# A change to a kernel

A Trainium2 kernel in raw Bass. Each change is traced through the code before it is run; then its result is given, and at the end why.

## The inputs

From the reference program:

~~~python
D_MODEL = 1024
BATCH = 1
SEQ = 256
DEPTH = 2
HEAD_DIM = 64
MIX_HEADS = D_MODEL // HEAD_DIM
A_HEADS = MIX_HEADS // 2
B_HEADS = MIX_HEADS - A_HEADS
C_HEADS = MIX_HEADS
C_KV_HEADS = max(1, C_HEADS // 8)
A_WIDTH = A_HEADS * HEAD_DIM
B_WIDTH = B_HEADS * HEAD_DIM
C_WIDTH = C_HEADS * HEAD_DIM
C_KV_WIDTH = C_KV_HEADS * HEAD_DIM
EVEN_IN = 4 * A_WIDTH + 4 * B_WIDTH
ODD_IN = 2 * C_WIDTH + 2 * C_KV_WIDTH
DILATED_PAIRS = ((128, 1), (512, 4), (2048, 16))
MOBA_BLOCK = 256
MOBA_TOPK = 3
MOBA_QCHUNK = 32
C_WINDOW = 128
BAND_BLOCK = 128
ROPE_THETA = 10000.0
NORM_EPS = 1e-6
NEG_INF = -1e30
N_EVEN = (DEPTH + 1) // 2
N_ODD = DEPTH // 2
kernel_name = "hybrid_dilated_moba_swa_sink_trunk"
_drawn_inputs = setup_inputs
def setup_inputs(seed: int = 0) -> dict:
    key = jax.random.key(seed)
    ks = jax.random.split(key, 16)
    def normal(k, shape, scale):
        return jax.random.normal(k, shape, jnp.float32) * scale
    def gain(k, shape):
        return 1.0 + 0.05 * jax.random.normal(k, shape, jnp.float32)
    return {
        'x': normal(ks[0], (BATCH, SEQ, D_MODEL), 1.0),
        'norm_even': gain(ks[1], (N_EVEN, D_MODEL)),
        'w_in_even': normal(ks[2], (N_EVEN, D_MODEL, EVEN_IN), D_MODEL ** -0.5),
        'w_out_even': normal(ks[3], (N_EVEN, A_WIDTH + B_WIDTH, D_MODEL), (A_WIDTH + B_WIDTH) ** -0.5),
        'qnorm_a': gain(ks[4], (N_EVEN, HEAD_DIM)),
        'knorm_a': gain(ks[5], (N_EVEN, HEAD_DIM)),
        'qnorm_b': gain(ks[6], (N_EVEN, HEAD_DIM)),
        'knorm_b': gain(ks[7], (N_EVEN, HEAD_DIM)),
        'norm_odd': gain(ks[8], (N_ODD, D_MODEL)),
        'w_in_odd': normal(ks[9], (N_ODD, D_MODEL, ODD_IN), D_MODEL ** -0.5),
        'w_out_odd': normal(ks[10], (N_ODD, C_WIDTH, D_MODEL), C_WIDTH ** -0.5),
        'qnorm_c': gain(ks[11], (N_ODD, HEAD_DIM)),
        'knorm_c': gain(ks[12], (N_ODD, HEAD_DIM)),
        'sinks_c': normal(ks[13], (N_ODD, C_HEADS), 1.0),
    }
def setup_inputs(seed=0):
    import zlib
    import numpy as np
    out = dict(_drawn_inputs(seed))
    spreads = {}
    factors = {'norm_even': 4.13,
     'qnorm_a': 8.0,
     'knorm_a': 8.0,
     'qnorm_b': 8.0,
     'knorm_b': 8.0,
     'norm_odd': 5.367,
     'qnorm_c': 8.0,
     'knorm_c': 8.0,
     'sinks_c': 20.188}
    for name, (base, spread) in spreads.items():
        noise = np.random.default_rng([zlib.crc32(name.encode()), seed]).standard_normal(out[name].shape)
        drawn = base * np.exp(spread * noise) if base else spread * noise
        out[name] = __import__('jax').numpy.asarray(drawn.astype(out[name].dtype))
    for name, factor in factors.items():
        out[name] = (out[name] * factor).astype(out[name].dtype)
    return out
~~~

## The kernel

This version passes the check below. Parts that the changes do not touch are left out, as marked.

~~~python
from contextlib import ExitStack
import numpy as np
import concourse.bass as bass
from concourse import mybir
F32 = mybir.dt.float32
F32R = mybir.dt.float32r
ALU = mybir.AluOpType
ACT = mybir.ActivationFunctionType
AX_X = mybir.AxisListType.X
P = 128
S = 256
T = S // P
D = 1024
K = D // P
HD = 64
HA = 8
HC = 16
NCOL = 512
CH = NCOL // HD
VW = HD + 1
EPS = 1e-6
NEG = -1e30
BIG = 3e38
ROPE_THETA = 10000.0
WINDOW = 128
CHUNKS = ([(n, NCOL) for n in ("qA", "kA", "vA", "qB", "kB", "vB", "zA", "zB", "o0", "o1")]
          + [("kvC", 256)] + [(n, NCOL) for n in ("qC0", "qC1", "zC0", "zC1", "p0", "p1")])
CHUNK = {n: i for i, (n, _) in enumerate(CHUNKS)}
PIECE = 1024
KPP = [PIECE // w for _, w in CHUNKS]
PIECES = [K // kpp for kpp in KPP]
FIRST_PIECE = [sum(PIECES[:i]) for i in range(len(CHUNKS))]
N_PIECES = sum(PIECES)
PER_DMA = 2
N_DMAS = N_PIECES // PER_DMA
RAW = 3
RING = 9
UNITS = [(c, t) for c in ("qA", "kA", "vA", "qB", "kB", "vB", "zA", "zB") for t in range(T)]
# ... lines 39 to 42 left out
UNIT = {u: i for i, u in enumerate(UNITS)}
def is_out(u):
    return UNITS[u][0][0] in "op"
QK = [u for u, (c, _) in enumerate(UNITS) if c[0] in "qk"]
ZU = [u for u, (c, _) in enumerate(UNITS) if c[0] == "z"]
VU = [u for u, (c, _) in enumerate(UNITS) if c[0] == "v"]
STAGED = [u for u in range(len(UNITS)) if u in QK or u in ZU]
PROJ = [u for u in range(len(UNITS)) if not is_out(u)]
OUTS = [u for u in range(len(UNITS)) if is_out(u)]
PARTS = {"q": 2, "k": 2, "v": 2, "z": 2, "o": 2, "p": 2, "kvC": 1, "qC0": 2, "qC1": 4, "zC0": 4, "zC1": 4}
SLOTS = []
for _u, (_c, _t) in enumerate(UNITS):
    _n = PARTS[_c] if _c in PARTS else PARTS[_c[0]]
    if _c in ("o0", "p0") and _t == 0:
        SLOTS += [(_u + j, i, _n) for i in range(_n) for j in range(2)]
    elif not (_c in ("o1", "p1") and _t == 0):
        SLOTS += [(_u, i, _n) for i in range(_n)]
N_SLOTS = len(SLOTS)
BEGIN = {u: min(n for n, s in enumerate(SLOTS) if s[0] == u) for u in range(len(UNITS))}
END = {u: max(n for n, s in enumerate(SLOTS) if s[0] == u) for u in range(len(UNITS))}
def end(chunk, t):
    return END[UNIT[chunk, t]]
STEPS = [("A", h) for h in range(HA)] + [("B", h) for h in range(HA)] + [("C", h) for h in range(HC)]
N_STEPS = len(STEPS)
SCORE_SLOTS = [end("kA", 1) + d for d in (4, 5, 7, 8, 10, 11, 13, 14)]
SCORE_SLOTS += [end("kB", 1) + 4 + d for d in range(HA)]
SCORE_SLOTS += [end("qC0", 1) + 6 + d for d in range(HC)]
TURN_SLOTS = [n + (2 if STEPS[s][0] == "C" else 1) for s, n in enumerate(SCORE_SLOTS)]
STEP_AT = {n: s for s, n in enumerate(SCORE_SLOTS)}
PROBS_AT = {n: s for s, n in enumerate(TURN_SLOTS)}
VALUE_AT = {n + 1: s for s, n in enumerate(TURN_SLOTS)}
assert len(STEP_AT) == len(PROBS_AT) == N_STEPS
PROBS = 3
TURN_AT = {}
for _i, _u in enumerate(QK):
    TURN_AT.setdefault(END[_u] + (5 if UNITS[_u] == ("qC0", 1) else 3), []).append(_i)
BATCHES = [(phase, t, half) for phase in range(4) for t in range(T) for half in range(2)]
BATCH = {b: i for i, b in enumerate(BATCHES)}
BATCH_AT = {0: [(0, 0, 0), (0, 0, 1)], 1: [(0, 1, 0), (0, 1, 1)],
            end("zB", 0) + 1: [(1, 0, 0)],
            end("zB", 1) + 3: [(1, 0, 1)], end("zB", 1) + 4: [(1, 1, 0), (1, 1, 1)],
            BEGIN[UNIT["o1", 1]]: [(2, 0, 0), (2, 0, 1)],
# ... lines 85 to 87 left out
BATCH_AT = {n: [BATCH[b] for b in bs] for n, bs in BATCH_AT.items()}
GATE_AT = {BEGIN[UNIT["zB", 0]]: [(0, 0, 0)], BEGIN[UNIT["zB", 0]] + 1: [(0, 1, 0)],
# ... lines 90 to 92 left out
GATES = [g for n in sorted(GATE_AT) for g in GATE_AT[n]]
JOBS = []
for _n in range(N_SLOTS):
# ... lines 96 to 98 left out
JOB = {j: i for i, j in enumerate(JOBS)}
def last_use(piece):
    c = max(i for i in range(len(CHUNKS)) if FIRST_PIECE[i] <= piece)
    return max(UNIT[CHUNKS[c][0], t] for t in range(T))
def split_slots():
    out = {-1: list(range(5))}
    p = 5
    for n in range(N_SLOTS):
        out[n] = []
        while p < N_PIECES and (p < RING or END[last_use(p - RING)] < n):
            c = max(i for i in range(len(CHUNKS)) if FIRST_PIECE[i] <= p)
            use = min(BEGIN[UNIT[CHUNKS[c][0], t]] for t in range(T))
            if len(out[n]) >= (1 if use > n + 2 else 2):
                break
            out[n].append(p)
            p += 1
    assert p == N_PIECES
    return out
SPLIT_AT = split_slots()
def bass_hybrid_dilated_moba_swa_sink_trunk(nc, x_d, w_d, gains_d, heads_d, cos_d, sin_d, masks_d, sinks_d, out_d):
    with ExitStack() as ctx:
        def sb(name, shape, dt=F32):
            return ctx.enter_context(nc.sbuf_tensor(name, shape, dt))
        def pb(name):
            return ctx.enter_context(nc.psum_tensor(name, [P, 512], F32))
        def sem(name):
            return ctx.enter_context(nc.semaphore(name))
        x_sb = sb("x_sb", [P, T, D])
        gains = sb("gains", [P, D])
        head_g = sb("head_g", [P, 2, 6, HD])
        cos_sb = sb("cos_sb", [P, T, HD])
        sin_sb = sb("sin_sb", [P, T, HD])
# ... lines 131 to 134 left out
        sinks = sb("sinks", [P, HC])
        neg_sinks = sb("neg_sinks", [P, HC])
        ident = sb("ident", [P, P])
        minus_half = sb("minus_half", [P, CH])
        raw = sb("raw", [P, RAW, PER_DMA, PIECE])
        w_hi = sb("w_hi", [P, RING, PIECE], F32R)
        w_lo = sb("w_lo", [P, RING, PIECE], F32R)
        a_hi = sb("a_hi", [P, K, S], F32R)
        a_lo = sb("a_lo", [P, K, S], F32R)
        act_src = sb("act_src", [P, T, D])
# ... lines 145 to 169 left out
        sc = [pb(f"sc{i}") for i in range(2)]
        tp = [pb(f"tp{i}") for i in range(2)]
        ob = [pb(f"ob{i}") for i in range(2)]
        x_in = [sem(f"x_in{t}") for t in range(T)]
        gain_in = [sem(f"gain_in{i}") for i in range(2)]
        gain_done = sem("gain_done")
        heads_in = sem("heads_in")
        tables_in = sem("tables_in")
        masks_in = sem("masks_in")
        first_in = sem("first_in")
        raw_in = [sem(f"raw_in{i}") for i in range(RAW)]
        hi_done = sem("hi_done")
        lo_done = sem("lo_done")
        const_done = sem("const_done")
        gp_chain = sem("gp_chain")
        dve_chain = sem("dve_chain")
        sumsq_done = sem("sumsq_done")
        rstd_done = sem("rstd_done")
        normed = sem("normed")
        turned = sem("turned")
        a_hi_done = sem("a_hi_done")
        a_lo_done = sem("a_lo_done")
        proj_done = sem("proj_done")
        out_added = sem("out_added")
# ... lines 194 to 209 left out
        sink_done = sem("sink_done")
        gated = sem("gated")
        stored = sem("stored")
        y_flat = y[:].rearrange("p t h d -> p (t h d)")
        block = ctx.enter_context(nc.Block())
        def parts_of(name):
            c = CHUNK[name]
            return CHUNKS[c][1], KPP[c], FIRST_PIECE[c]
        def probs_in_sbuf(eng, s):
            if s < HA:
                eng.wait_ge(probs_counted, s + 1)
            else:
                eng.wait_ge(probs_copied, s - HA + 1)
        def bank_free(eng, j):
            if j >= 2:
                kind, i = JOBS[j - 2]
                if kind == "turn":
                    eng.wait_ge(qk_ready, i + 1)
                elif kind == "probs":
                    probs_in_sbuf(eng, i)
                else:
                    eng.wait_ge(a_lo_done, i + 1)
        def query_scale(mixer, h, t):
            col = {"A": 0, "B": 2, "C": 4 + 2 * (h // CH)}[mixer] + t
            return r_qry[:, col, h % CH:h % CH + 1]
        def q_of(mixer, h):
            side = HD * (h % 2)
            return qk_t[side:side + HD, {"A": 0, "B": 8, "C": 0}[mixer] + h // 2, :]
# ... lines 238 to 246 left out
        SCORES_NEED = {"A": QK.index(UNIT["kA", 1]), "B": QK.index(UNIT["kB", 1]),
                       "C0": QK.index(UNIT["qC0", 1]), "C1": QK.index(UNIT["qC1", 1])}
        @block.sync
        def _(sp):
            sp.dma_start(y_flat[0:1, 0:D], gains_d[:, 0:D]).then_inc(gain_in[0], 16)
            sp.dma_start(x_sb[:, 0, :], x_d[0:P, :]).then_inc(x_in[0], 16)
            sp.dma_start(raw[:, 0, 0, :], w_d[0, :, 0:PIECE]).then_inc(first_in, 16)
            sp.dma_start(x_sb[:, 1, :], x_d[P:S, :]).then_inc(x_in[1], 16)
            sp.dma_start(raw[:, 0, 1, :], w_d[0, :, PIECE:2 * PIECE]).then_inc(raw_in[0], 16)
            for d in range(1, N_DMAS):
                if d >= RAW:
                    sp.wait_ge(lo_done, PER_DMA * (d - RAW + 1))
                sp.dma_start(raw[:, d % RAW, :, :].rearrange("p a n -> p (a n)"),
                             w_d[d, :, :]).then_inc(raw_in[d % RAW], 16)
                if d == 1:
                    sp.dma_start(y_flat[0:1, D:D + 12 * HD], heads_d).then_inc(heads_in, 16)
                    sp.dma_start(cos_sb[:], cos_d.rearrange("(t p) n -> p t n", p=P)).then_inc(tables_in, 16)
                    sp.dma_start(sin_sb[:], sin_d.rearrange("(t p) n -> p t n", p=P)).then_inc(tables_in, 16)
                if d == 3:
                    sp.dma_start(masks[:], masks_d[:, 0:6 * P].rearrange("p (m n) -> p m n", m=3)
                                 ).then_inc(masks_in, 16)
                    sp.dma_start(count_t[:], masks_d[:, 6 * P:9 * P]).then_inc(masks_in, 16)
                    sp.dma_start(sinks[:], sinks_d.to_broadcast([P, HC])).then_inc(masks_in, 16)
                if d == 4:
                    sp.wait_ge(normed, 4)
                    sp.dma_start(gains[:], gains_d[:, D:2 * D].to_broadcast([P, D])).then_inc(gain_in[1], 16)
            for i, u in enumerate(OUTS[4:]):
                name, t = UNITS[u]
                c = int(name[1]) * NCOL
                sp.wait_ge(out_added, 4 + i + 1)
                sp.dma_start(out_d[t * P:(t + 1) * P, c:c + NCOL], x_sb[:, t, c:c + NCOL]).then_inc(stored, 16)
            sp.wait_ge(stored, 16 * 4)
        @block.gpsimd
        def _(pool):
            steps = [0]
            def chain(ins):
                steps[0] += 1
                ins.then_inc(gp_chain, 1)
                pool.wait_ge(gp_chain, steps[0])
            chain(nc.gpsimd.memset(minus_half[:], -0.5))
            chain(nc.gpsimd.memset(ident[:], 0.0))
            pool.wait_ge(gain_in[0], 16)
            nc.gpsimd.partition_broadcast(gains[:], y_flat[0:1, 0:D], P).then_inc(gain_done, 1)
            nc.gpsimd.affine_select(out=ident[:], in_=ident[:], compare_op=ALU.not_equal, fill=1.0, base=0,
                                    pattern=[[-1, P]], channel_multiplier=1).then_inc(const_done, 1)
            for v in (va, vb, vc):
                nc.gpsimd.memset(v[:, :, :, HD:VW], 2.0).then_inc(const_done, 1)
            def row_norm(i):
                pool.wait_ge(sumsq_done, 2 * (i + 1))
                chain(nc.gpsimd.tensor_tensor(ms[:, i:i + 1], ssq[:, i, 0:1], ssq[:, i, 1:2], ALU.add))
                chain(nc.gpsimd.tensor_scalar(ms[:, i:i + 1], ms[:, i:i + 1], 1.0 / D, EPS, ALU.mult, ALU.add))
                chain(nc.gpsimd.tensor_tensor(rstd[:, i:i + 1], ms[:, i:i + 1], minus_half[:, 0:1], ALU.pow))
                nc.gpsimd.tensor_scalar(half_rstd[:, i:i + 1], rstd[:, i:i + 1], 0.5, None,
                                        ALU.mult).then_inc(rstd_done, 1)
            def head_norm(i):
                u = QK[i]
                name, t = UNITS[u]
                n = 2 if name == "kvC" else CH
                pool.wait_ge(msq_done, i + 1)
                if i >= 2:
                    pool.wait_ge(rotated, i - 1)
                    pool.wait_ge(qk_rstd, i - 1)
                chain(nc.gpsimd.tensor_scalar(r_tmp[:, i % 2, 0:n], msq[:, i % 2, 0:n], 1.0 / HD, EPS,
                                              ALU.mult, ALU.add))
                if name[0] == "k":
                    nc.gpsimd.tensor_tensor(r_key[:, i % 2, 0:n], r_tmp[:, i % 2, 0:n], minus_half[:, 0:n],
                                            ALU.pow).then_inc(qk_rstd, 1)
                else:
                    col = {"qA": 0, "qB": 2, "qC0": 4, "qC1": 6}[name] + t
                    chain(nc.gpsimd.tensor_tensor(r_qry[:, col, :], r_tmp[:, i % 2, :], minus_half[:], ALU.pow))
                    nc.gpsimd.tensor_scalar(r_qry[:, col, :], r_qry[:, col, :], -float(HD) ** -0.5, None,
                                            ALU.mult).then_inc(qk_rstd, 1)
            row_norm(0)
            row_norm(1)
            pool.wait_ge(heads_in, 16)
            chain(nc.gpsimd.partition_broadcast(head_g[:].rearrange("p a b n -> p (a b n)"),
                                                y_flat[0:1, D:D + 12 * HD], P))
            pool.wait_ge(tables_in, 32)
            for t in range(T):
                for dst, src, g in ((rope_c, cos_sb, 0), (rope_s, sin_sb, 1)):
                    nc.gpsimd.tensor_tensor(dst[:, t, :, :], head_g[:, g, :, :],
                                            src[:, t:t + 1, :].to_broadcast([P, 6, HD]),
                                            ALU.mult).then_inc(const_done, 1)
            qk_end = {}
            for i, u in enumerate(QK):
                qk_end.setdefault(END[u] + 1, []).append(i)
            for n in range(N_SLOTS):
                for i in qk_end.get(n, []):
                    head_norm(i)
                for t in range(T):
                    if n == END[UNIT["o1", t]] + 1:
                        row_norm(2 + t)
        @block.scalar
        def _(act):
            def sum_squares(i, half):
                t = i % 2
                if half == 0 and i < 2:
                    act.wait_ge(x_in[t], 16)
                n = 2 * i + half
                if n >= 1:
                    act.wait_ge(sumsq_done, n)
                if i >= 2:
                    act.wait_ge(head_copied, HC)
                nc.scalar.activation(ob[0][:], x_sb[:, t, half * NCOL:(half + 1) * NCOL], ACT.Square,
                                     accum_out=ssq[:, i, half:half + 1]).then_inc(sumsq_done, 1)
            def split_hi(p):
                d = p // PER_DMA
                if p == 0:
                    act.wait_ge(first_in, 16)
                else:
                    act.wait_ge(raw_in[d % RAW], 16 * (d // RAW + 1))
                if p >= RING:
                    act.wait_ge(proj_done, last_use(p - RING) + 1)
                nc.scalar.activation(w_hi[:, p % RING, :], raw[:, d % RAW, p % PER_DMA, :],
                                     ACT.Copy).then_inc(hi_done, 1)
            def batch_hi(b):
                phase, t, half = BATCHES[b]
                act.wait_ge(turned, b + 1)
                if phase > 0:
                    before = {1: UNIT["zB", t], 2: UNIT["o1", t], 3: UNIT["zC1", t]}[phase]
                    act.wait_ge(proj_done, before + 1)
                nc.scalar.activation(a_hi[:, 4 * half:4 * half + 4, t * P:(t + 1) * P],
                                     tp[JOB["batch", b] % 2][:].rearrange("p (k n) -> p k n", k=4),
                                     ACT.Copy).then_inc(a_hi_done, 1)
            def read_unit(u):
                name, t = UNITS[u]
                act.wait_ge(proj_done, u + 1)
                bank = acc[u % 2]
                row = 2 * int(u > UNIT["o1", 1]) + t
                act.wait_ge(rstd_done, row + 1)
                scale, half_scale = rstd[:, row:row + 1], half_rstd[:, row:row + 1]
                if u in STAGED:
                    e = STAGED.index(u)
                    if e >= 2:
                        former = STAGED[e - 2]
                        if former in QK:
                            act.wait_ge(rotated, QK.index(former) + 1)
                        else:
                            act.wait_ge(silu_done, ZU.index(former) + 1)
                    width = 2 * HD if name == "kvC" else NCOL
                    nc.scalar.activation(stage[:, e % 2, 0:width], bank[:, 0:width], ACT.Copy, scale=scale)
                    if name == "kvC":
                        nc.scalar.activation(vc[:, t, :, 0:HD],
                                             bank[:, width:2 * width].rearrange("p (h d) -> p h d", h=2),
                                             ACT.Copy, scale=scale).then_inc(v_ready, 1)
                    fn, scale = (ACT.Tanh, half_scale) if name[0] == "z" else (ACT.Square, scale)
                    nc.scalar.activation(stage2[:, e % 2, 0:width], bank[:, 0:width], fn,
                                         scale=scale).then_inc(staged, 1)
                else:
                    v = va if name == "vA" else vb
                    nc.scalar.activation(v[:, t, :, 0:HD], bank[:].rearrange("p (h d) -> p h d", h=HA),
                                         ACT.Copy, scale=scale).then_inc(v_ready, 1)
            def copy_turned(i):
                name, t = UNITS[QK[i]]
                act.wait_ge(qk_turned, i + 1)
                cols = slice(t * P, (t + 1) * P)
                bank = tp[JOB["turn", i] % 2]
                if name == "kvC":
                    nc.scalar.activation(kc_t[:, cols], bank[:, 0:P], ACT.Copy).then_inc(qk_ready, 1)
                else:
                    at = {"qA": 0, "kA": 4, "qB": 8, "kB": 12, "qC0": 0, "qC1": 4}[name]
                    if name[1] == "C":
                        act.wait_ge(scores_done, HA)
                    nc.scalar.activation(qk_t[:, at:at + 4, cols], bank[:].rearrange("p (k n) -> p k n", k=4),
                                         ACT.Copy).then_inc(qk_ready, 1)
# ... lines 412 to 421 left out
            def copy_probs(s):
                act.wait_ge(probs_turned, s + 1)
                if s >= 2:
                    act.wait_ge(head_done, s - 1)
                nc.scalar.activation(probs_t[:, s % 2, :], tp[JOB["probs", s] % 2][:, 0:3 * P],
                                     ACT.Copy).then_inc(probs_copied, 1)
            assert SPLIT_AT[-1] == [0, 1, 2, 3, 4]
            batch_hi(0)
            batch_hi(1)
            split_hi(0)
            split_hi(1)
            batch_hi(2)
            batch_hi(3)
            split_hi(2)
            for t in range(T):
                sum_squares(t, 0)
                sum_squares(t, 1)
            split_hi(3)
            split_hi(4)
            for n in range(N_SLOTS):
                for i in TURN_AT.get(n, []):
                    copy_turned(i)
                if n in PROBS_AT and PROBS_AT[n] >= HA:
                    copy_probs(PROBS_AT[n])
                for b in BATCH_AT.get(n, []):
                    if b >= 4:
                        batch_hi(b)
                for u in range(len(UNITS)):
                    if n == END[u] + 1 and not is_out(u):
                        read_unit(u)
                if n in STEP_AT:
# ... lines 453 to 461 left out
        def _(pe):
            def project(n):
# ... lines 464 to 468 left out
                if part == 0:
                    if u >= 2:
# ... lines 471 to 474 left out
                        else:
                            pe.wait_ge(v_ready, VU.index(u - 2) + 1)
                for k in range(K * part // parts, K * (part + 1) // parts):
                    p = first + k // kpp
                    if k % 4 == 0:
                        pe.wait_ge(a_lo_done, BATCH[phase, t, k // 4] + 1)
                    if k % kpp == 0 or k == K * part // parts:
                        pe.wait_ge(lo_done, p + 1)
                    cols = slice((k % kpp) * width, (k % kpp + 1) * width)
                    hi, lo = w_hi[:, p % RING, cols], w_lo[:, p % RING, cols]
# ... lines 485 to 526 left out
                last.then_inc(qk_turned, 1)
            def turn_batch(b):
                phase, t, half = BATCHES[b]
                if phase in (0, 2):
                    pe.wait_ge(normed, 2 * phase + 2 * t + half + 1)
                else:
                    pe.wait_ge(gated, GATES.index((phase // 2, t, half)) + 1)
                bank_free(pe, JOB["batch", b])
                for j in range(4):
                    c = half * NCOL + j * P
                    last = nc.tensor.transpose(tp[JOB["batch", b] % 2][:, j * P:(j + 1) * P],
                                               act_src[:, t, c:c + P], ident[:])
                last.then_inc(turned, 1)
            pe.wait_ge(const_done, 4)
            for n in range(N_SLOTS):
                for i in TURN_AT.get(n, []):
# ... lines 543 to 553 left out
        def _(dve):
            steps = [0]
            def chain(ins):
                steps[0] += 1
                ins.then_inc(dve_chain, 1)
                dve.wait_ge(dve_chain, steps[0])
            def split_lo(p):
                dve.wait_ge(hi_done, p + 1)
                nc.vector.tensor_tensor(w_lo[:, p % RING, :], raw[:, p // PER_DMA % RAW, p % PER_DMA, :],
                                        w_hi[:, p % RING, :].bitcast(F32), ALU.subtract).then_inc(lo_done, 1)
            def apply_gain(layer, t, half):
                cols = slice(half * NCOL, (half + 1) * NCOL)
                if layer == 0:
                    dve.wait_ge(gain_done, 1)
                    dve.wait_ge(x_in[t], 16)
                else:
                    dve.wait_ge(gain_in[1], 16)
                    dve.wait_ge(out_added, 2 * t + half + 1)
                    dve.wait_ge(turned, BATCH[1, t, 1] + 1)
                nc.vector.tensor_tensor(act_src[:, t, cols], x_sb[:, t, cols], gains[:, cols],
                                        ALU.mult).then_inc(normed, 1)
            def batch_lo(b):
                _, t, half = BATCHES[b]
                dve.wait_ge(a_hi_done, b + 1)
                cols = slice(t * P, (t + 1) * P)
                nc.vector.tensor_tensor(a_lo[:, 4 * half:4 * half + 4, cols],
                                        tp[JOB["batch", b] % 2][:].rearrange("p (k n) -> p k n", k=4),
                                        a_hi[:, 4 * half:4 * half + 4, cols].bitcast(F32),
                                        ALU.subtract).then_inc(a_lo_done, 1)
            def rotate(u):
                name, t = UNITS[u]
                i, e = QK.index(u), STAGED.index(u)
# ... lines 586 to 589 left out
                if i >= 2:
                    dve.wait_ge(qk_rstd, i - 1)
                    dve.wait_ge(qk_turned, i - 1)
                if i == 0:
                    dve.wait_ge(const_done, 8)
                nc.vector.tensor_reduce(msq[:, i % 2, 0:n],
                                        stage2[:, e % 2, 0:w].rearrange("p (h d) -> p h d", h=n),
                                        AX_X, ALU.add).then_inc(msq_done, 1)
# ... lines 598 to 617 left out
            def silu(u):
                name, t = UNITS[u]
                e, half = STAGED.index(u), ["zA", "zB", "zC0", "zC1"].index(name) % 2
                dve.wait_ge(staged, e + 1)
                dve.wait_ge(turned, BATCH[0 if name in ("zA", "zB") else 2, t, 1] + 1)
                nc.vector.scalar_tensor_tensor(out=act_src[:, t, half * NCOL:(half + 1) * NCOL],
                                               in0=stage2[:, e % 2, :], scalar=1.0, in1=stage[:, e % 2, :],
                                               op0=ALU.add, op1=ALU.mult).then_inc(silu_done, 1)
            def gate(layer, t, half):
                heads = slice(half * CH, (half + 1) * CH)
                dve.wait_ge(head_copied, HC * layer + CH * (half + 1))
                dve.wait_ge(silu_done, ZU.index(UNIT[[["zA", "zB"], ["zC0", "zC1"]][layer][half], t]) + 1)
                g = act_src[:, t, half * NCOL:(half + 1) * NCOL].rearrange("p (h d) -> p h d", h=CH)
                nc.vector.tensor_tensor(g, g, y[:, t, heads, 0:HD], ALU.mult).then_inc(gated, 1)
            def mask(s):
                mixer, h = STEPS[s]
                c = s if s < HC else s - HC
                m = masks[:, "ABC".index(mixer), :]
                need = mixer if mixer != "C" else f"C{h // CH}"
                dve.wait_ge(scores_done, s + 1)
                dve.wait_ge(qk_rstd, SCORES_NEED[need] + 1)
                if s >= PROBS:
                    dve.wait_ge(probs_turned, s - PROBS + 1)
                first = BIG if mixer != "C" else neg_sinks[:, h:h + 1]
                for t, cols, mk in ((0, slice(0, P), m[:, P:2 * P]), (1, slice(P, 3 * P), m)):
                    last = nc.vector.tensor_tensor_reduce(out=probs[:, s % PROBS, cols], in0=sc[s % 2][:, cols], in1=mk,
                                                          scale=query_scale(mixer, h, t), scalar=first,
                                                          op0=ALU.add, op1=ALU.min, accum_out=neg_m[:, c, t:t + 1])
                last.then_inc(masked, 1)
# ... lines 647 to 653 left out
            def copy_head(s):
                c = s if s < HC else s - HC
                o = ob[s % 2][:, 0:2 * VW].rearrange("p (t d) -> p t d", t=T)
                dve.wait_ge(head_done, s + 1)
                if s == 0:
                    dve.wait_ge(const_done, 8)
                if s >= HC:
                    dve.wait_ge(gated, 4)
                    dve.wait_ge(sink_done, c + 1)
# ... lines 663 to 670 left out
            def add_residual(u):
                name, t = UNITS[u]
                c = int(name[1]) * NCOL
                dve.wait_ge(proj_done, u + 1)
                if name[0] == "p":
                    dve.wait_ge(normed, 8)
                nc.vector.tensor_tensor(x_sb[:, t, c:c + NCOL], x_sb[:, t, c:c + NCOL], acc[u % 2][:],
                                        ALU.add).then_inc(out_added, 1)
            apply_gain(0, 0, 0)
            apply_gain(0, 0, 1)
            batch_lo(0)
            batch_lo(1)
            split_lo(0)
            apply_gain(0, 1, 0)
            split_lo(1)
            apply_gain(0, 1, 1)
            batch_lo(2)
            batch_lo(3)
            for p in (2, 3, 4):
                split_lo(p)
            dve.wait_ge(masks_in, 48)
            chain(nc.vector.tensor_scalar(neg_sinks[:], sinks[:], -1.0, None, ALU.mult))
            for n in range(N_SLOTS):
                if n in STEP_AT:
                    mask(STEP_AT[n])
# ... lines 696 to 700 left out
                    if not (n == END[UNIT["zC1", 1]] + 1 and t == 1):
                        gate(layer, t, half)
                for b in BATCH_AT.get(n, []):
                    if b >= 4:
                        batch_lo(b)
                for u in range(len(UNITS)):
                    if n == END[u] + 1:
# ... lines 708 to 710 left out
                            silu(u)
                        elif is_out(u):
                            add_residual(u)
                            if UNITS[u][0][0] == "o":
                                apply_gain(1, UNITS[u][1], int(UNITS[u][0][1]))
                if n == END[UNIT["zC1", 1]] + 1:
                    gate(1, 1, 1)
                for p in SPLIT_AT[n]:
# ... lines 719 to 724 left out
    cols = (heads[:, None] * HD + np.arange(HD)[None, :]).reshape(-1)
# ... lines 726 to 733 left out
        half = slice(i * NCOL, (i + 1) * NCOL)
# ... lines 735 to 751 left out
    return (np.concatenate([cos, cos], axis=1).astype(np.float32),
            np.concatenate([-sin, sin], axis=1).astype(np.float32), np.ascontiguousarray(m))
def kernel(**inputs):
# ... lines 755 to 761 left out
    arrays = {
        "x": a["x"][0],
        "w": w,
        "gains": np.concatenate([a["norm_even"][0], a["norm_odd"][0]])[None, :],
        "heads": np.concatenate(g + swapped)[None, :],
        "cos": cos,
        "sin": sin,
# ... lines 769 to 773 left out
    args = [nc.dram_tensor(f"in_{k}", v.shape, mybir.dt.from_np(v.dtype), kind="ExternalInput").ap()
            for k, v in arrays.items()]
    out = nc.dram_tensor("out", (S, D), F32, kind="ExternalOutput").ap()
# ... lines 777 to 780 left out
~~~

## The check

Each version is built for the chip and then run in the instruction-level simulator with its race detector on. The run must end, and the outputs must be finite and agree with the reference within bounds. A version can fail by a data race, a semaphore race, a deadlock, NaN or inf, wrong values, a read of memory that it has not written, or a refusal by the build. The simulator fills memory that was never written with NaN and refuses most reads of bytes that still belong to an earlier tile.

## Change 1, to the kernel above

~~~diff
--- before.py
+++ after.py
@@ -47,9 +47,8 @@
 ZU = [u for u, (c, _) in enumerate(UNITS) if c[0] == "z"]
 VU = [u for u, (c, _) in enumerate(UNITS) if c[0] == "v"]
 STAGED = [u for u in range(len(UNITS)) if u in QK or u in ZU]
-PROJ = [u for u in range(len(UNITS)) if not is_out(u)]
 OUTS = [u for u in range(len(UNITS)) if is_out(u)]
-PARTS = {"q": 2, "k": 2, "v": 2, "z": 2, "o": 2, "p": 2, "kvC": 1, "qC0": 2, "qC1": 4, "zC0": 4, "zC1": 4}
+PARTS = {"qA": 4, "q": 2, "k": 2, "v": 2, "z": 2, "o": 2, "p": 2, "kvC": 1, "qC0": 2, "qC1": 4, "zC0": 4, "zC1": 4}
 SLOTS = []
 for _u, (_c, _t) in enumerate(UNITS):
     _n = PARTS[_c] if _c in PARTS else PARTS[_c[0]]
@@ -75,10 +74,11 @@
 PROBS = 3
 TURN_AT = {}
 for _i, _u in enumerate(QK):
-    TURN_AT.setdefault(END[_u] + (5 if UNITS[_u] == ("qC0", 1) else 3), []).append(_i)
+    _n = END[_u] + 5 if UNITS[_u] == ("qC0", 1) else BEGIN[_u + 2] if _u < UNIT["qB", 0] else END[_u] + 3
+    TURN_AT.setdefault(_n, []).append(_i)
 BATCHES = [(phase, t, half) for phase in range(4) for t in range(T) for half in range(2)]
 BATCH = {b: i for i, b in enumerate(BATCHES)}
-BATCH_AT = {0: [(0, 0, 0), (0, 0, 1)], 1: [(0, 1, 0), (0, 1, 1)],
+BATCH_AT = {0: [(0, 0, 0), (0, 0, 1)], 3: [(0, 1, 0), (0, 1, 1)],
             end("zB", 0) + 1: [(1, 0, 0)],
             end("zB", 1) + 3: [(1, 0, 1)], end("zB", 1) + 4: [(1, 1, 0), (1, 1, 1)],
             BEGIN[UNIT["o1", 1]]: [(2, 0, 0), (2, 0, 1)],
@@ -100,12 +100,13 @@
 def last_use(piece):
     c = max(i for i in range(len(CHUNKS)) if FIRST_PIECE[i] <= piece)
     return max(UNIT[CHUNKS[c][0], t] for t in range(T))
+BATCH1_AT = 3
 def split_slots():
-    out = {-1: list(range(5))}
-    p = 5
+    out = {-1: list(range(4))}
+    p = 4
     for n in range(N_SLOTS):
         out[n] = []
-        while p < N_PIECES and (p < RING or END[last_use(p - RING)] < n):
+        while n > BATCH1_AT and p < N_PIECES and (p < RING or END[last_use(p - RING)] < n):
             c = max(i for i in range(len(CHUNKS)) if FIRST_PIECE[i] <= p)
             use = min(BEGIN[UNIT[CHUNKS[c][0], t]] for t in range(T))
             if len(out[n]) >= (1 if use > n + 2 else 2):
@@ -124,7 +125,8 @@
         def sem(name):
             return ctx.enter_context(nc.semaphore(name))
         x_sb = sb("x_sb", [P, T, D])
-        gains = sb("gains", [P, D])
+        gains = sb("gains", [P, 2, K])
+        head_row = sb("head_row", [1, 12 * HD])
         head_g = sb("head_g", [P, 2, 6, HD])
         cos_sb = sb("cos_sb", [P, T, HD])
         sin_sb = sb("sin_sb", [P, T, HD])
@@ -170,13 +172,12 @@
         sc = [pb(f"sc{i}") for i in range(2)]
         tp = [pb(f"tp{i}") for i in range(2)]
         ob = [pb(f"ob{i}") for i in range(2)]
-        x_in = [sem(f"x_in{t}") for t in range(T)]
-        gain_in = [sem(f"gain_in{i}") for i in range(2)]
-        gain_done = sem("gain_done")
+        x_in = [sem(f"x_in{i}") for i in range(2 * T)]
+        gain_in = sem("gain_in")
         heads_in = sem("heads_in")
         tables_in = sem("tables_in")
         masks_in = sem("masks_in")
-        first_in = sem("first_in")
+        early_in = [sem(f"early_in{i}") for i in range(2)]
         raw_in = [sem(f"raw_in{i}") for i in range(RAW)]
         hi_done = sem("hi_done")
         lo_done = sem("lo_done")
@@ -185,7 +186,6 @@
         dve_chain = sem("dve_chain")
         sumsq_done = sem("sumsq_done")
         rstd_done = sem("rstd_done")
-        normed = sem("normed")
         turned = sem("turned")
         a_hi_done = sem("a_hi_done")
         a_lo_done = sem("a_lo_done")
@@ -210,7 +210,6 @@
         sink_done = sem("sink_done")
         gated = sem("gated")
         stored = sem("stored")
-        y_flat = y[:].rearrange("p t h d -> p (t h d)")
         block = ctx.enter_context(nc.Block())
         def parts_of(name):
             c = CHUNK[name]
@@ -228,7 +227,7 @@
                 elif kind == "probs":
                     probs_in_sbuf(eng, i)
                 else:
-                    eng.wait_ge(a_lo_done, i + 1)
+                    eng.wait_ge(a_lo_done, 4 * (i + 1))
         def query_scale(mixer, h, t):
             col = {"A": 0, "B": 2, "C": 4 + 2 * (h // CH)}[mixer] + t
             return r_qry[:, col, h % CH:h % CH + 1]
@@ -248,28 +247,27 @@
                        "C0": QK.index(UNIT["qC0", 1]), "C1": QK.index(UNIT["qC1", 1])}
         @block.sync
         def _(sp):
-            sp.dma_start(y_flat[0:1, 0:D], gains_d[:, 0:D]).then_inc(gain_in[0], 16)
-            sp.dma_start(x_sb[:, 0, :], x_d[0:P, :]).then_inc(x_in[0], 16)
-            sp.dma_start(raw[:, 0, 0, :], w_d[0, :, 0:PIECE]).then_inc(first_in, 16)
-            sp.dma_start(x_sb[:, 1, :], x_d[P:S, :]).then_inc(x_in[1], 16)
-            sp.dma_start(raw[:, 0, 1, :], w_d[0, :, PIECE:2 * PIECE]).then_inc(raw_in[0], 16)
-            for d in range(1, N_DMAS):
+            sp.dma_start(x_sb[:, 0, 0:NCOL], x_d[0:P, 0:NCOL]).then_inc(x_in[0], 16)
+            sp.dma_start(x_sb[:, 0, NCOL:D], x_d[0:P, NCOL:D]).then_inc(x_in[1], 16)
+            sp.dma_start(gains[:], gains_d.rearrange("p (l k) -> p l k", l=2)).then_inc(gain_in, 16)
+            for d in range(2):
+                sp.dma_start(raw[:, d, 0, :], w_d[d, :, 0:PIECE]).then_inc(early_in[d], 16)
+                sp.dma_start(raw[:, d, 1, :], w_d[d, :, PIECE:2 * PIECE]).then_inc(raw_in[d], 16)
+            sp.dma_start(head_row[:], heads_d).then_inc(heads_in, 16)
+            sp.dma_start(x_sb[:, 1, 0:NCOL], x_d[P:S, 0:NCOL]).then_inc(x_in[2], 16)
+            sp.dma_start(x_sb[:, 1, NCOL:D], x_d[P:S, NCOL:D]).then_inc(x_in[3], 16)
+            sp.dma_start(cos_sb[:], cos_d.rearrange("(t p) n -> p t n", p=P)).then_inc(tables_in, 16)
+            sp.dma_start(sin_sb[:], sin_d.rearrange("(t p) n -> p t n", p=P)).then_inc(tables_in, 16)
+            for d in range(2, N_DMAS):
                 if d >= RAW:
                     sp.wait_ge(lo_done, PER_DMA * (d - RAW + 1))
                 sp.dma_start(raw[:, d % RAW, :, :].rearrange("p a n -> p (a n)"),
                              w_d[d, :, :]).then_inc(raw_in[d % RAW], 16)
-                if d == 1:
-                    sp.dma_start(y_flat[0:1, D:D + 12 * HD], heads_d).then_inc(heads_in, 16)
-                    sp.dma_start(cos_sb[:], cos_d.rearrange("(t p) n -> p t n", p=P)).then_inc(tables_in, 16)
-                    sp.dma_start(sin_sb[:], sin_d.rearrange("(t p) n -> p t n", p=P)).then_inc(tables_in, 16)
-                if d == 3:
+                if d == 4:
                     sp.dma_start(masks[:], masks_d[:, 0:6 * P].rearrange("p (m n) -> p m n", m=3)
                                  ).then_inc(masks_in, 16)
                     sp.dma_start(count_t[:], masks_d[:, 6 * P:9 * P]).then_inc(masks_in, 16)
                     sp.dma_start(sinks[:], sinks_d.to_broadcast([P, HC])).then_inc(masks_in, 16)
-                if d == 4:
-                    sp.wait_ge(normed, 4)
-                    sp.dma_start(gains[:], gains_d[:, D:2 * D].to_broadcast([P, D])).then_inc(gain_in[1], 16)
             for i, u in enumerate(OUTS[4:]):
                 name, t = UNITS[u]
                 c = int(name[1]) * NCOL
@@ -285,8 +283,6 @@
                 pool.wait_ge(gp_chain, steps[0])
             chain(nc.gpsimd.memset(minus_half[:], -0.5))
             chain(nc.gpsimd.memset(ident[:], 0.0))
-            pool.wait_ge(gain_in[0], 16)
-            nc.gpsimd.partition_broadcast(gains[:], y_flat[0:1, 0:D], P).then_inc(gain_done, 1)
             nc.gpsimd.affine_select(out=ident[:], in_=ident[:], compare_op=ALU.not_equal, fill=1.0, base=0,
                                     pattern=[[-1, P]], channel_multiplier=1).then_inc(const_done, 1)
             for v in (va, vb, vc):
@@ -316,17 +312,19 @@
                     chain(nc.gpsimd.tensor_tensor(r_qry[:, col, :], r_tmp[:, i % 2, :], minus_half[:], ALU.pow))
                     nc.gpsimd.tensor_scalar(r_qry[:, col, :], r_qry[:, col, :], -float(HD) ** -0.5, None,
                                             ALU.mult).then_inc(qk_rstd, 1)
+            pool.wait_ge(heads_in, 16)
+            chain(nc.gpsimd.partition_broadcast(head_g[:].rearrange("p a b n -> p (a b n)"), head_row[:], P))
             row_norm(0)
-            row_norm(1)
-            pool.wait_ge(heads_in, 16)
-            chain(nc.gpsimd.partition_broadcast(head_g[:].rearrange("p a b n -> p (a b n)"),
-                                                y_flat[0:1, D:D + 12 * HD], P))
             pool.wait_ge(tables_in, 32)
             for t in range(T):
                 for dst, src, g in ((rope_c, cos_sb, 0), (rope_s, sin_sb, 1)):
                     nc.gpsimd.tensor_tensor(dst[:, t, :, :], head_g[:, g, :, :],
                                             src[:, t:t + 1, :].to_broadcast([P, 6, HD]),
                                             ALU.mult).then_inc(const_done, 1)
+                if t == 0:
+                    row_norm(1)
+            pool.wait_ge(masks_in, 48)
+            nc.gpsimd.tensor_scalar(neg_sinks[:], sinks[:], -1.0, None, ALU.mult).then_inc(const_done, 1)
             qk_end = {}
             for i, u in enumerate(QK):
                 qk_end.setdefault(END[u] + 1, []).append(i)
@@ -340,8 +338,8 @@
         def _(act):
             def sum_squares(i, half):
                 t = i % 2
-                if half == 0 and i < 2:
-                    act.wait_ge(x_in[t], 16)
+                if i < 2:
+                    act.wait_ge(x_in[2 * t + half], 16)
                 n = 2 * i + half
                 if n >= 1:
                     act.wait_ge(sumsq_done, n)
@@ -351,8 +349,8 @@
                                      accum_out=ssq[:, i, half:half + 1]).then_inc(sumsq_done, 1)
             def split_hi(p):
                 d = p // PER_DMA
-                if p == 0:
-                    act.wait_ge(first_in, 16)
+                if p in (0, 2):
+                    act.wait_ge(early_in[d], 16)
                 else:
                     act.wait_ge(raw_in[d % RAW], 16 * (d // RAW + 1))
                 if p >= RING:
@@ -365,9 +363,18 @@
                 if phase > 0:
                     before = {1: UNIT["zB", t], 2: UNIT["o1", t], 3: UNIT["zC1", t]}[phase]
                     act.wait_ge(proj_done, before + 1)
-                nc.scalar.activation(a_hi[:, 4 * half:4 * half + 4, t * P:(t + 1) * P],
-                                     tp[JOB["batch", b] % 2][:].rearrange("p (k n) -> p k n", k=4),
-                                     ACT.Copy).then_inc(a_hi_done, 1)
+                bank, cols = tp[JOB["batch", b] % 2], slice(t * P, (t + 1) * P)
+                if phase in (0, 2):
+                    if b == 0:
+                        act.wait_ge(gain_in, 16)
+                    for j in range(4):
+                        k = 4 * half + j
+                        nc.scalar.activation(a_hi[:, k, cols], bank[:, j * P:(j + 1) * P], ACT.Copy,
+                                             scale=gains[:, phase // 2, k:k + 1]).then_inc(a_hi_done, 1)
+                else:
+                    nc.scalar.activation(a_hi[:, 4 * half:4 * half + 4, cols],
+                                         bank[:].rearrange("p (k n) -> p k n", k=4),
+                                         ACT.Copy).then_inc(a_hi_done, 4)
             def read_unit(u):
                 name, t = UNITS[u]
                 act.wait_ge(proj_done, u + 1)
@@ -425,27 +432,26 @@
                     act.wait_ge(head_done, s - 1)
                 nc.scalar.activation(probs_t[:, s % 2, :], tp[JOB["probs", s] % 2][:, 0:3 * P],
                                      ACT.Copy).then_inc(probs_copied, 1)
-            assert SPLIT_AT[-1] == [0, 1, 2, 3, 4]
+            assert SPLIT_AT[-1] == [0, 1, 2, 3]
             batch_hi(0)
             batch_hi(1)
             split_hi(0)
             split_hi(1)
-            batch_hi(2)
-            batch_hi(3)
+            sum_squares(0, 0)
+            sum_squares(0, 1)
             split_hi(2)
-            for t in range(T):
-                sum_squares(t, 0)
-                sum_squares(t, 1)
             split_hi(3)
-            split_hi(4)
             for n in range(N_SLOTS):
                 for i in TURN_AT.get(n, []):
                     copy_turned(i)
                 if n in PROBS_AT and PROBS_AT[n] >= HA:
                     copy_probs(PROBS_AT[n])
                 for b in BATCH_AT.get(n, []):
-                    if b >= 4:
+                    if b >= 2:
                         batch_hi(b)
+                if n == BATCH1_AT:
+                    sum_squares(1, 0)
+                    sum_squares(1, 1)
                 for u in range(len(UNITS)):
                     if n == END[u] + 1 and not is_out(u):
                         read_unit(u)
@@ -476,8 +482,8 @@
                             pe.wait_ge(v_ready, VU.index(u - 2) + 1)
                 for k in range(K * part // parts, K * (part + 1) // parts):
                     p = first + k // kpp
-                    if k % 4 == 0:
-                        pe.wait_ge(a_lo_done, BATCH[phase, t, k // 4] + 1)
+                    if k % 4 == 0 or phase in (0, 2):
+                        pe.wait_ge(a_lo_done, 4 * BATCH[phase, t, k // 4] + (k % 4 + 1 if phase in (0, 2) else 4))
                     if k % kpp == 0 or k == K * part // parts:
                         pe.wait_ge(lo_done, p + 1)
                     cols = slice((k % kpp) * width, (k % kpp + 1) * width)
@@ -527,15 +533,18 @@
                 last.then_inc(qk_turned, 1)
             def turn_batch(b):
                 phase, t, half = BATCHES[b]
-                if phase in (0, 2):
-                    pe.wait_ge(normed, 2 * phase + 2 * t + half + 1)
+                src = x_sb if phase in (0, 2) else act_src
+                if phase == 0:
+                    pe.wait_ge(x_in[2 * t + half], 16)
+                elif phase == 2:
+                    pe.wait_ge(out_added, 2 * t + half + 1)
                 else:
                     pe.wait_ge(gated, GATES.index((phase // 2, t, half)) + 1)
                 bank_free(pe, JOB["batch", b])
                 for j in range(4):
                     c = half * NCOL + j * P
                     last = nc.tensor.transpose(tp[JOB["batch", b] % 2][:, j * P:(j + 1) * P],
-                                               act_src[:, t, c:c + P], ident[:])
+                                               src[:, t, c:c + P], ident[:])
                 last.then_inc(turned, 1)
             pe.wait_ge(const_done, 4)
             for n in range(N_SLOTS):
@@ -561,25 +570,23 @@
                 dve.wait_ge(hi_done, p + 1)
                 nc.vector.tensor_tensor(w_lo[:, p % RING, :], raw[:, p // PER_DMA % RAW, p % PER_DMA, :],
                                         w_hi[:, p % RING, :].bitcast(F32), ALU.subtract).then_inc(lo_done, 1)
-            def apply_gain(layer, t, half):
-                cols = slice(half * NCOL, (half + 1) * NCOL)
-                if layer == 0:
-                    dve.wait_ge(gain_done, 1)
-                    dve.wait_ge(x_in[t], 16)
-                else:
-                    dve.wait_ge(gain_in[1], 16)
-                    dve.wait_ge(out_added, 2 * t + half + 1)
-                    dve.wait_ge(turned, BATCH[1, t, 1] + 1)
-                nc.vector.tensor_tensor(act_src[:, t, cols], x_sb[:, t, cols], gains[:, cols],
-                                        ALU.mult).then_inc(normed, 1)
             def batch_lo(b):
-                _, t, half = BATCHES[b]
-                dve.wait_ge(a_hi_done, b + 1)
-                cols = slice(t * P, (t + 1) * P)
-                nc.vector.tensor_tensor(a_lo[:, 4 * half:4 * half + 4, cols],
-                                        tp[JOB["batch", b] % 2][:].rearrange("p (k n) -> p k n", k=4),
-                                        a_hi[:, 4 * half:4 * half + 4, cols].bitcast(F32),
-                                        ALU.subtract).then_inc(a_lo_done, 1)
+                phase, t, half = BATCHES[b]
+                bank, cols = tp[JOB["batch", b] % 2], slice(t * P, (t + 1) * P)
+                dve.wait_ge(a_hi_done, 4 * (b + 1))
+                if phase in (0, 2):
+                    if b == 0:
+                        dve.wait_ge(gain_in, 16)
+                    for j in range(4):
+                        k = 4 * half + j
+                        nc.vector.scalar_tensor_tensor(out=a_lo[:, k, cols], in0=bank[:, j * P:(j + 1) * P],
+                                                       scalar=gains[:, phase // 2, k:k + 1],
+                                                       in1=a_hi[:, k, cols].bitcast(F32),
+                                                       op0=ALU.mult, op1=ALU.subtract).then_inc(a_lo_done, 1)
+                else:
+                    ks = slice(4 * half, 4 * half + 4)
+                    nc.vector.tensor_tensor(a_lo[:, ks, cols], bank[:].rearrange("p (k n) -> p k n", k=4),
+                                            a_hi[:, ks, cols].bitcast(F32), ALU.subtract).then_inc(a_lo_done, 4)
             def rotate(u):
                 name, t = UNITS[u]
                 i, e = QK.index(u), STAGED.index(u)
@@ -590,8 +597,8 @@
                 if i >= 2:
                     dve.wait_ge(qk_rstd, i - 1)
                     dve.wait_ge(qk_turned, i - 1)
-                if i == 0:
-                    dve.wait_ge(const_done, 8)
+                if i < 2:
+                    dve.wait_ge(const_done, 6 + 2 * i)
                 nc.vector.tensor_reduce(msq[:, i % 2, 0:n],
                                         stage2[:, e % 2, 0:w].rearrange("p (h d) -> p h d", h=n),
                                         AX_X, ALU.add).then_inc(msq_done, 1)
@@ -619,7 +626,8 @@
                 name, t = UNITS[u]
                 e, half = STAGED.index(u), ["zA", "zB", "zC0", "zC1"].index(name) % 2
                 dve.wait_ge(staged, e + 1)
-                dve.wait_ge(turned, BATCH[0 if name in ("zA", "zB") else 2, t, 1] + 1)
+                if name[1] == "C":
+                    dve.wait_ge(turned, BATCH[1, t, 1] + 1)
                 nc.vector.scalar_tensor_tensor(out=act_src[:, t, half * NCOL:(half + 1) * NCOL],
                                                in0=stage2[:, e % 2, :], scalar=1.0, in1=stage[:, e % 2, :],
                                                op0=ALU.add, op1=ALU.mult).then_inc(silu_done, 1)
@@ -636,6 +644,8 @@
                 need = mixer if mixer != "C" else f"C{h // CH}"
                 dve.wait_ge(scores_done, s + 1)
                 dve.wait_ge(qk_rstd, SCORES_NEED[need] + 1)
+                if s == HC:
+                    dve.wait_ge(const_done, 9)
                 if s >= PROBS:
                     dve.wait_ge(probs_turned, s - PROBS + 1)
                 first = BIG if mixer != "C" else neg_sinks[:, h:h + 1]
@@ -655,8 +665,6 @@
                 c = s if s < HC else s - HC
                 o = ob[s % 2][:, 0:2 * VW].rearrange("p (t d) -> p t d", t=T)
                 dve.wait_ge(head_done, s + 1)
-                if s == 0:
-                    dve.wait_ge(const_done, 8)
                 if s >= HC:
                     dve.wait_ge(gated, 4)
                     dve.wait_ge(sink_done, c + 1)
@@ -673,23 +681,14 @@
                 c = int(name[1]) * NCOL
                 dve.wait_ge(proj_done, u + 1)
                 if name[0] == "p":
-                    dve.wait_ge(normed, 8)
+                    dve.wait_ge(turned, BATCH[2, t, 1] + 1)
+                    dve.wait_ge(sumsq_done, 8)
                 nc.vector.tensor_tensor(x_sb[:, t, c:c + NCOL], x_sb[:, t, c:c + NCOL], acc[u % 2][:],
                                         ALU.add).then_inc(out_added, 1)
-            apply_gain(0, 0, 0)
-            apply_gain(0, 0, 1)
             batch_lo(0)
             batch_lo(1)
-            split_lo(0)
-            apply_gain(0, 1, 0)
-            split_lo(1)
-            apply_gain(0, 1, 1)
-            batch_lo(2)
-            batch_lo(3)
-            for p in (2, 3, 4):
+            for p in SPLIT_AT[-1]:
                 split_lo(p)
-            dve.wait_ge(masks_in, 48)
-            chain(nc.vector.tensor_scalar(neg_sinks[:], sinks[:], -1.0, None, ALU.mult))
             for n in range(N_SLOTS):
                 if n in STEP_AT:
                     mask(STEP_AT[n])
@@ -701,7 +700,7 @@
                     if not (n == END[UNIT["zC1", 1]] + 1 and t == 1):
                         gate(layer, t, half)
                 for b in BATCH_AT.get(n, []):
-                    if b >= 4:
+                    if b >= 2:
                         batch_lo(b)
                 for u in range(len(UNITS)):
                     if n == END[u] + 1:
@@ -711,8 +710,6 @@
                             silu(u)
                         elif is_out(u):
                             add_residual(u)
-                            if UNITS[u][0][0] == "o":
-                                apply_gain(1, UNITS[u][1], int(UNITS[u][0][1]))
                 if n == END[UNIT["zC1", 1]] + 1:
                     gate(1, 1, 1)
                 for p in SPLIT_AT[n]:
@@ -762,7 +759,7 @@
     arrays = {
         "x": a["x"][0],
         "w": w,
-        "gains": np.concatenate([a["norm_even"][0], a["norm_odd"][0]])[None, :],
+        "gains": np.concatenate([a[k][0].reshape(K, P).T for k in ("norm_even", "norm_odd")], axis=1),
         "heads": np.concatenate(g + swapped)[None, :],
         "cos": cos,
         "sin": sin,
~~~

### Trace

1. The diff, in order.
 - Tables: `PROJ` deleted; qA has 4 parts; qA/kA turns at `BEGIN[_u + 2]`; batches 2 and 3 move to slot 3; splits start with pieces 0..3 and resume after slot 3.
 - Buffers: `gains` [128, 2, 8]; new `head_row` [1, 768]; `y_flat` deleted.
 - Semaphores: four `x_in`, one `gain_in`, two `early_in`; `normed`, `gain_done`, `first_in` deleted. `bank_free` counts fours.
 - SP: x in halves, weight DMAs 0 and 1 in halves, masks at d == 4.
 - Pool: head broadcast first, `row_norm(1)` between rope tables, `neg_sinks` added.
 - ACT: per-k scaled `batch_hi`; sums of row 1 at slot 3.
 - PE: per-k `a_lo_done` waits; transposes `x_sb` in phases 0 and 2.
 - DVE: `apply_gain` deleted; `batch_lo` multiplies by the gain; waits change in `rotate`, `silu`, `mask`, `copy_head`, `add_residual`; the masks wait is gone.
 - Host: gains as [128, 16].

2. Slots. qA0 has slots 0-3, qA1 4-7, kA 8-11, vA 12-15, qB 16-19. Turns: qA0 at 8, qA1 at `BEGIN[3]` = 10, kA0 at 12, kA1 at 14. `SCORE_SLOTS` starts at 11+4 = 15, after the copy at 14. Only qA0's turn moves relative to `END + 3`. Everything after qA shifts by four slots.

3. Are pieces split in time? Slots 0..3 have none. Slot 4: use is 8 > 6, so one piece, 4. Slot 5: piece 5. Slot 6: 8 > 8 is false, so 6 and 7. Slot 7: 8. Slot 8: piece 9, since `END[last_use(0)]` = 7 < 8. Then 9: 10; 10: 11; 11: 12; 12: 13 (kA1 ended at 11); 13: 14; 14: 15; 15: 16; 16: 17 (vA1 ended at 15). kA needs 4..7 from slot 8, vA 8..11 from 12, qB 12..15 from 16. All are ahead, and slots 8 to 16 take one piece each.

4. Raw ring. `split_hi(0)` waits `early_in[0]`, 1 waits `raw_in[0]` 16, 2 `early_in[1]`, 3 `raw_in[1]` 16, 4 and 5 `raw_in[2]` 16, 6 `raw_in[0]` 32. DMA d=3 is issued after `lo_done` 2, and `lo_done` 2 follows `hi_done` 2, so the increment to 32 cannot meet the wait for 16. Each semaphore has one DMA in flight, which matters because the Trainium skill's page on DMA warns that two in flight on one semaphore can meet a wait early.

5. Does startup hang? PE slot 0 needs `x_in[0]`, `x_in[1]` and `const_done` 4 (select plus three memsets, no input wait before them now). ACT and DVE handle batches 0, 1 and pieces 0..3. At slot 3 batch 2 takes job 2: `bank_free` waits for batch 0, `a_lo_done` 4, already reached before the DVE loop. Batch 3 needs 8. ACT `batch_hi(2)` waits `turned` 3, DVE waits `a_hi_done` 12. Slot 4 of PE then waits 4*2+1 = 9. No cycle.

6. Counts. Every batch adds 4 to both `a_hi_done` and `a_lo_done`, either four times 1 or one `then_inc(..., 4)`. `BATCH[phase, t, k // 4]` times 4 plus `k % 4 + 1` names the exact k tile; k=7 of t=1 in phase 0 gives 4*3+4 = 16. Phases 1 and 3 wait only at `k % 4 == 0` with +4; zA's and qC's phases wait at each k, so a part beginning at k=2 is covered. The last batch, 15, gives 64.

7. Bank sharing in `batch_hi`/`batch_lo`: DVE reads tp only after `a_hi_done` 4(b+1), so after all four ACT reads. PE rewrites the bank after `a_lo_done` 4(i+1). No two engines meet on a bank here.

8. Operands. ACT Copy with a [P,1] scale is already the form in `read_unit`. The `scalar_tensor_tensor` has one PSUM tensor, one SBUF tensor and a fp32 pointer scalar, all starting at partition 0. The limit of one PSUM tensor input for VectorE, as the Trainium skill's PSUM page gives it, holds. The result is x*g minus its f32r part, as before.

9. Gain layout: `reshape(K, P).T` gives [p, k] = gain[128k + p]; the transposed tile j of half has k = 4*half + j on partition p. Layer 0 is columns 0..7, layer 1 8..15, matching `l=2`. Both `gain_in` waits, in ACT and in DVE, come at b == 0. How `kernel` hands arrays over is left out.

10. Does `mask` read `masks` unordered, now that `dve.wait_ge(masks_in, 48)` is gone? mask(0) on DVE reads `masks` written by DMA. It waits `qk_rstd` >= index(kA,1)+1 = 4. Pool raises `qk_rstd` only in `head_norm`, and Pool's queue holds `pool.wait_ge(masks_in, 48)` before the slot loop. So the DMAs precede every `qk_rstd` increment, and the suspicion closes at that wait.

11. Can that Pool wait hang? The masks DMA follows SP's wait for `lo_done` 4. Pieces 0..3 are split before the DVE loop, which needs nothing from `head_norm`. It cannot. `neg_sinks` gives `const_done` 9, waited for at s == HC; earlier steps use BIG.

12. Pool against ACT and DVE: `row_norm(0)` needs `sumsq_done` 2, made before the loops. `rotate(0)` at slot 4 waits `const_done` 6 (4 plus rope t=0), before `row_norm(1)`. `row_norm(1)` needs `sumsq_done` 4 from ACT slot 3. `rotate(1)` waits 8 at slot 8, and `read_unit(1)` waits `rstd_done` 2. `rotate(2)` at 10 needs `qk_turned` 1 from slot 8. All are earlier events.

13. Deleted waits. `copy_head`'s 8 is already held by DVE since `rotate(1)`. `silu` for A/B writes `act_src`, which nothing has read or written before; for C it waits `turned` 6 or 8, the phase-1 transposes. `y` is no longer a staging row, so no DMA touches it.

14. `x_sb` readers and writers. `o` adds follow `proj_done`, later on PE than the phase-0 transposes, and ACT's first sums precede `staged` increments DVE has waited for. `p` adds wait for `turned` of (2, t, 1), covering PE's new reads, and `sumsq_done` 8, covering ACT's. Phase 2 transposes wait `out_added` 2t+half+1; the pairing in `SLOTS` gives the order o0/0, o1/0, o0/1, o1/1, so it matches.

15. Does phase 2 deadlock, since DVE's `batch_lo` stands before `add_residual` in a slot? The slots of (2,1,*) are left out. The old `normed` increment came in the same DVE place immediately after `out_added`, so the new dependency is met no later than the old one.

16. `head_row` is written by DMA, `heads_in` waited for, then broadcast under `chain`. Memory shrinks by about 1 KiB. `PROJ`, `y_flat` and `normed` have no printed user left; unprinted lines cannot be judged.

17. Weighing: no fault found. The riskiest change is the dropped DVE wait on `masks_in`, closed by Pool's `pool.wait_ge(masks_in, 48)` ahead of every `qk_rstd`. Next is `x_sb` read by PE in phase 2, closed by the `turned` wait in `add_residual`. A pass is the forecast, with left-out lines as the remaining doubt.

Verdict before the run: it passes the check (chance of passing: 88 in 100).

### Result

The version passed the check.

## Why change 1 passed

A near version failed with a data race:

~~~text
PsumBankConflict: PSUM bank conflict (core 0): DVE READ(tp0) and the earlier Activation READ(tp0) both use PSUM bank 4, partitions 0-31, and nothing orders them: the earlier instruction is Activation instruction #4 and engine DVE is only synchronized with Activation instructions through #1.
Prior Instruction I-294 : ACT Activation out=[dt.float32r@a_hi_set+768:[[2048, 128], [1, 128]]] in=[dt.float32@tp0_set+384:[[512, 128], [1, 128]], 0, dt.float32@gains_set+3:[[16, 128], [1, 1]], 0] func=ActivationFunctionType.Copy  update:S[a_hi_done]++1
[cut]
~~~

From that version to this one:

~~~diff
--- before.py
+++ after.py
@@ -574,4 +574,5 @@
                 phase, t, half = BATCHES[b]
                 bank, cols = tp[JOB["batch", b] % 2], slice(t * P, (t + 1) * P)
+                dve.wait_ge(a_hi_done, 4 * (b + 1))
                 if phase in (0, 2):
                     if b == 0:
@@ -579,5 +580,4 @@
                     for j in range(4):
                         k = 4 * half + j
-                        dve.wait_ge(a_hi_done, 4 * b + j + 1)
                         nc.vector.scalar_tensor_tensor(out=a_lo[:, k, cols], in0=bank[:, j * P:(j + 1) * P],
                                                        scalar=gains[:, phase // 2, k:k + 1],
@@ -585,5 +585,4 @@
                                                        op0=ALU.mult, op1=ALU.subtract).then_inc(a_lo_done, 1)
                 else:
-                    dve.wait_ge(a_hi_done, 4 * (b + 1))
                     ks = slice(4 * half, 4 * half + 4)
                     nc.vector.tensor_tensor(a_lo[:, ks, cols], bank[:].rearrange("p (k n) -> p k n", k=4),
~~~

The place most likely to break is the shared read of a `tp` bank. In phases 0 and 2 `batch_hi` now makes four Activation reads of one bank, each raising `a_hi_done` by 1, and `batch_lo` makes four Vector reads of the same bank. `dve.wait_ge(a_hi_done, 4 * (b + 1))` stands before the Vector loop, so all four Activation reads are complete first: value 4 for batch 0.

The near version waited `4 * b + j + 1` inside the loop. For b = 0, j = 0 that is 1, so Vector could read columns 0 to 127 of `tp0` while Activation was still on later quarters. The message names that pair: a DVE read of `tp0`, synchronized only through Activation #1, against Activation #4, I-294, which reads `tp0` at +384 with gain column 3, thus k = 3. The data dependence was met tile by tile; the bank was not kept apart.

The rule is in the Trainium skill's PSUM page: two engines may not be in one bank and 32-partition quadrant at once, reads against reads included, even at disjoint columns. The message applies the same rule.

On the other side, `bank_free` waits `a_lo_done` of `4 * (i + 1)` before PE rewrites the bank. The parent had one Activation read and one Vector read per batch, ordered by `a_hi_done` of b + 1.

The trace in hindsight. The forecast was right. Step 7 decided it: DVE reads `tp` "only after `a_hi_done` 4(b+1)", after all four Activation reads, and PE returns only after `a_lo_done` 4(i+1). Step 17 ranked the dropped `masks_in` wait as the riskiest change, while the near version broke at the bank of step 7. Steps 14 and 15 leaned partly on left-out slots for phase 2; the pass settles, for the simulator, that no deadlock arises there. It also settles the doubt in step 16 about unprinted users of deleted names. The chip itself was not run.

To carry over. When one PSUM read is split into several increments and another engine reads the same bank, check that its wait covers the last read of the bank, even where its data needs only the first.
